# A change to a kernel

A Trainium2 kernel in raw Bass. Each change is traced through the code before it is run; then its result is given, and at the end why.

## The inputs

From the reference program:

~~~python
D_MODEL = 1024
BATCH = 1
SEQ = 512
DEPTH = 1
PLE_DIM = 256
MLA_HEADS = 4
QK_NOPE_DIM = 128
QK_ROPE_DIM = 64
QK_HEAD_DIM = QK_NOPE_DIM + QK_ROPE_DIM
V_HEAD_DIM = 128
Q_LORA_RANK = 256
KV_LORA_RANK = 128
ROPE_THETA = 10000.0
MLA_WIDTH = MLA_HEADS * V_HEAD_DIM
Q_BLOCK = 128
MLSTM_HEADS = 4
MLSTM_HEAD_DIM = 128
MLSTM_WIDTH = MLSTM_HEADS * MLSTM_HEAD_DIM
CONV_WIDTH = 4
CHUNK = 64
D_MIX = MLA_WIDTH + MLSTM_WIDTH
IN_SIZES = (Q_LORA_RANK, KV_LORA_RANK, QK_ROPE_DIM, MLSTM_WIDTH, MLSTM_WIDTH, MLSTM_WIDTH, MLSTM_WIDTH, MLSTM_HEADS, MLSTM_HEADS)
D_IN = sum(IN_SIZES)
D_FF = ((8 * D_MODEL + 3 * 256 - 1) // (3 * 256)) * 256
EPS = 1e-6
DIFF_HEADS = 4
DIFF_HEAD_DIM = 64
DIFF_WIDTH = DIFF_HEADS * 2 * DIFF_HEAD_DIM
FOX_HEADS = 8
FOX_HEAD_DIM = 64
FOX_WIDTH = FOX_HEADS * FOX_HEAD_DIM
MIX_WIDTH = DIFF_WIDTH + FOX_WIDTH
IN_COLS = 3 * DIFF_WIDTH + 3 * FOX_WIDTH + FOX_HEADS
D_FF_2 = 4 * D_MODEL
N_BUCKETS = 32
MAX_DISTANCE = 128
NEG = -1e30
def setup_inputs(seed=0):
    out = dict(first_inputs(seed))
    for name, value in second_inputs(seed + 1).items():
        if name != "x":
            out[name + "_2"] = value
    return out
def setup_inputs(seed=0):
    import zlib
    import numpy as np
    out = dict(_drawn_inputs(seed))
    spreads = {}
    factors = {'q_norm': 4.841,
     'kv_norm': 2.756,
     'conv_b': 14.835,
     'gate_bias_i': 200.0,
     'b_f_2': 48.032,
     'lam_q1_2': 200.0,
     'lam_k1_2': 4.229,
     'lam_q2_2': 120.336,
     'lam_k2_2': 21.592,
     'subln_g_2': 2.743,
     'mlstm_norm': 5.226}
    for name, (base, spread) in spreads.items():
        noise = np.random.default_rng([zlib.crc32(name.encode()), seed]).standard_normal(out[name].shape)
        drawn = base * np.exp(spread * noise) if base else spread * noise
        out[name] = __import__('jax').numpy.asarray(drawn.astype(out[name].dtype))
    for name, factor in factors.items():
        out[name] = (out[name] * factor).astype(out[name].dtype)
    return out
~~~

## The kernel

This version passes the check below. Parts that the changes do not touch are left out, as marked.

~~~python
import math
from contextlib import ExitStack
import numpy as np
import concourse.bass as bass
from concourse import mybir
F32 = mybir.dt.float32
F32R = mybir.dt.float32r
I32 = mybir.dt.int32
ALU = mybir.AluOpType
ACT = mybir.ActivationFunctionType
AXIS_X = mybir.AxisListType.X
P = 128
S = 512
ST = S // P
# ... lines 15 to 19 left out
ML_H, ML_D, ML_W, TAPS = 4, 128, 512, 4
# ... lines 21 to 42 left out
SLAB = 8
# ... lines 44 to 50 left out
GROUP = 4
SLAB0, NSLABS = {}, 0
for _name, _n in PHASES:
    SLAB0[_name] = NSLABS
# ... lines 55 to 74 left out
SPLITS = ([f"mv{t}" for t in range(ST)] + ["r"] + [f"mq{h}" for h in range(4)] + [f"mk{h}" for h in range(4)]
          + ["cq0", "cq1", "ckv", "kpe0", "kpe1", "qpe0", "qpe1"] + [f"v{t}" for t in range(ST)]
          + ["kn0", "qn0", "kn1", "qn1", "kn2", "qn2", "kn3", "qn3", "p0", "p1"]
          + [f"dv{t}" for t in range(ST)] + ["dq0", "dk0"] + [f"bias{h}" for h in range(4)]
          + ["dq1", "dk1", "dq2", "dk2", "dq3", "dk3", "fq0", "fk0", "fq1", "fk1"]
          + [f"fv{t}" for t in range(ST)] + ["ncum", "fq2", "fk2", "fq3", "fk3"])
SPLIT_NO = {name: n for n, name in enumerate(SPLITS)}
# ... lines 82 to 90 stand in the diff
_s = _e = _u = _h = 0
for _name in ATTN:
    SCORE0[_name], EXP0[_name], UNIT0[_name], HEAD0[_name] = _s, _e, _u, _h
    _s += HEADS[_name] * ST * PER_UNIT[_name][0]
    _e += HEADS[_name] * ST * PER_UNIT[_name][1]
    _u += HEADS[_name] * ST
    _h += HEADS[_name]
# ... lines 98 to 111 stand in the diff
def at_head(a, step, lag):
    h = (step - lag) // ST
    return h if step >= lag and (step - lag) % ST == 0 and h < HEADS[a] else None
def first_turn(it):
    return isinstance(it, int) and it == 0
def plan_psum(sem):
    uses, freed = {}, {}
    def use(key, bank, full, free, turns=1, step=0):
        uses[key] = (bank, freed.get(bank), full)
        freed[bank] = (free[0], free[1] + (turns - 1) * step)
    def slab(name, n=0):
        return (sem.slab_used, SLAB0[name] + n + 1)
    def split(name):
        return (sem.operand_lo, SPLIT_NO[name] + 1)
    def stat(name, used, value, bank_of=STAT_BANK):
        n = NORM_NO[name]
        use(("stat", name), bank_of, (sem.stat_ready, n + 1), (sem.root_done, n + 1))
        use(("spread", name), bank_of, (sem.spread_ready, n + 1), (used, value))
    def fill(key):
        if key[:2] in ("kn", "qn"):
            filled = slab({"k": "ukv", "q": "uq"}[key[0]]) if key[2] == "3" else (sem.operand_filled, SPLIT_NO[key] + 1 - SPLIT_NO["kn1"])
# ... lines 133 to 149 stand in the diff
                n = SCORE0[a] + per * u + j
                if a == "ml" and j == 1:
                    free = (sem.gated, u + 1)
                else:
                    free = (sem.exp_done, EXP0[a] + PER_UNIT[a][1] * u + j + 1)
                use(("score", a, u, j), SCORE_BANKS[n % 3], (sem.score_ready, n + 1), free)
            n = UNIT0[a] + u
            use(("pT", a, u), PT_BANKS[n % 2], (sem.pT_ready, n + 1), (sem.pT_lo, n + 1))
# ... lines 158 to 164 stand in the diff
    stat("attn_pre", sem.rstd_copied, 1)
    use("gates1", 4, slab("gates1"), (sem.gate_rows, 2))
    for n, name in enumerate([f"mq{h}" for h in range(4)] + [f"mk{h}" for h in range(4)]):
        use(name, (5, 6, 0, 1, 2, 3, 5, 6)[n], slab(name[:2], int(name[2])), (sem.conv_in, n + 1))
# ... lines 169 to 176 stand in the diff
        use(f"qpe{n}", n, slab("uqpe"), (sem.rope_read, 2 + n // 2))
    for t in range(ST):
        use(f"v{t}", 4 + t, (sem.values_ready, t + 1), split(f"v{t}"))
    use("kn0", 0, (sem.first_head, 1), split("kn0"))
    use("qn0", 1, (sem.first_head, 2), split("qn0"))
    attention("mla")
    for i in range(2):
        use(("out1", i), i, (sem.slab_used, SLAB0["out1"] + i + 1), (sem.sq_done, SQ0["attn_post"] + i + 1), 4, 2)
    stat("attn_post", sem.y_scaled, KD)
    stat("ffn_pre", sem.rstd_copied, 2)
    def glu_free(i):
        return (sem.gate_scaled if i % 2 == 0 else sem.up_scaled, i // 2 + 1)
    for i in range(GROUP):
        use(("first", "glu", i), i, (sem.slab_used, SLAB0["glu"] + GROUP), glu_free(i))
    for i in range(4):
        use(("glu", i), (4, 5, 6, 0)[i], (sem.slab_used, SLAB0["glu"] + i + 1), glu_free(i), KF1 // 2, 2)
    for i in range(2):
        use(("down1", i), i, (sem.slab_used, SLAB0["down1"] + 3 * i + 3), (sem.sq_done, SQ0["ffn_post"] + i + 1), 4, 2)
    stat("ffn_post", sem.y_scaled, 2 * KD)
    for n in range(KD):
        use(f"proj{n}", (2, 3, 4, 5, 6, 0, 1, 2)[n], (sem.slab_used, SLAB0["proj"] + n // 4 + 1), (sem.proj_done, n + 1))
    for i in range(GROUP):
        use(("first", "ple", i), 3 + i, (sem.slab_used, SLAB0["ple"] + GROUP), (sem.ple_sigmoid, i + 1))
    for i in range(2):
        use(("ple", i), i, (sem.slab_used, SLAB0["ple"] + i + 1), (sem.ple_sigmoid, i + 1), 4, 2)
    for t in range(ST):
        use(f"dv{t}", t, slab("dv", 3), split(f"dv{t}"))
    stat("pre_2", sem.rstd_copied, 3)
    for h in range(DF_H):
        use(("bias", h), (4, 5, 6, 4)[h], (sem.bias_ready, h + 1), (sem.bias_row, h + 1))
    for n, name in enumerate(("dq0", "dk0", "dq1")):
        use(name, (5, 6, 4)[n], slab(name), (sem.projected, n + 1))
# ... lines 209 to 231 left out
        self.slab_hi = new("slab_hi")
        self.slab_lo = new("slab_lo")
# ... lines 234 to 262 left out
        self.operand_hi = new("operand_hi")
        self.operand_lo = new("operand_lo")
# ... lines 265 to 271 left out
        self.pT_ready = new("pT_ready")
        self.pT_hi = new("pT_hi")
        self.pT_lo = new("pT_lo")
        self.ctx_ready = new("ctx_ready")
# ... lines 276 to 278 left out
        self.mix_lo = new("mix_lo")
        self.rank_copied = new("rank_copied")
# ... lines 281 to 285 left out
        self.rope_read = new("rope_read")
# ... lines 287 to 298 left out
        self.projected = new("projected")
# ... lines 300 to 318 left out
def build(nc, xT, pT_in, pos_in, cols_in, square_in, onehot_in, relb_in, stream, out):
    scratch = nc.dram_tensor("bias_rows", [DF_H, P, S], F32, kind="Internal").ap()
    with ExitStack() as ctx:
        def sb(name, shape, dt):
            return ctx.enter_context(nc.sbuf_tensor(name, shape, dt))
        h_sb = sb("residual", [P, KD, S], F32)
# ... lines 325 to 331 stand in the diff
        square_r = sb("square_r", [P, 2, P], F32R)
# ... lines 333 to 339 stand in the diff
        sub_gain = sb("sub_gain", [P, 1], F32)
        lam_inv = sb("lam_inv", [P, 1], F32)
        bank = [ctx.enter_context(nc.psum_tensor(f"bank{n}", [P, S], F32)) for n in range(8)]
        ident, mask, ones = square[:, 0], square[:, 1], square[:, 2]
        ident_r, mask_r = square_r[:, 0], square_r[:, 1]
        def t(n):
            return tiles[:, n]
        def ar(n):
            return arena[:, n]
        def col(name, n=0):
            return cols[:, COLS[name] + n:COLS[name] + n + 1]
        sem = Semaphores(lambda name: ctx.enter_context(nc.semaphore(name)))
        uses = plan_psum(sem)
        slab_loaded = [ctx.enter_context(nc.semaphore(f"slab_loaded{n}")) for n in range(2)]
        x_loaded = [ctx.enter_context(nc.semaphore(f"x_loaded{k}")) for k in range(KD)]
        def full(eng, key, it=0, step=0):
            b, _, (filled, value) = uses[key]
            eng.wait_ge(filled, at(value, it, step))
            return bank[b]
        def bias_tile(part, h):
# ... lines 360 to 365 stand in the diff
            if a == "df":
                return (2 * v) % 8
            return v % 4
        def exp_slot(a, v, j):
            if a == "ml":
                return (2 * v) % 4
            if a == "df":
# ... lines 373 to 382 left out
        def _(sp):
# ... lines 384 to 389 left out
            with sp.Fori(1, NSLABS // 2) as it:
                for n in range(2):
                    sp.wait_ge(sem.slab_lo, it * 2 + (n - 1))
                    load(it * 2 + n, n)
            for n in range(NSLABS // 2 * 2, NSLABS):
                sp.wait_ge(sem.slab_lo, n - 1)
# ... lines 396 to 420 left out
        def _(pe):
            def claim(key):
                b, before, _ = uses[key]
# ... lines 424 to 426 left out
            def three(o, ws, xs, first, last):
                pe.matmul(o, ws[0], xs[0], start=first, stop=False)
                pe.matmul(o, ws[0], xs[1], start=False, stop=False)
                return pe.matmul(o, ws[1], xs[0], start=False, stop=last)
            def slab(n, slot, blk, width=P):
                return [w[:, slot, blk * P:blk * P + width] for w in (w_hi, w_lo)]
# ... lines 433 to 442 left out
            def features(key, slot, blk, xs):
                o = claim(key)
                for k, x in enumerate(xs):
                    last = three(o[:, :], slab(0, slot, blk + k), x, k == 0, k == len(xs) - 1)
                return last
            def tokens(key, name, fresh=None):
                for n in range(KD // 2):
                    slot = arrived(name, n)
                    for k in (2 * n, 2 * n + 1):
                        if fresh is not None:
                            u_ready(fresh, k)
                        for i in range(ST):
# ... lines 455 to 457 left out
                            last = three(o[:, :], x, w, k == 0, k == KD - 1)
                    last.then_inc(sem.slab_used, 1)
            def group(keys, name, r):
                for n in range(KD // 2):
                    slot = arrived(name, n)
                    for k in (2 * n, 2 * n + 1):
                        u_ready(r, k)
                        for i, key in enumerate(keys):
                            o = claim(key) if k == 0 else bank[uses[key][0]]
                            last = three(o[:, :], slab(0, slot, (k % 2) * GROUP + i), u(k), k == 0, k == KD - 1)
                    last.then_inc(sem.slab_used, 1)
            def stat(name):
                n = NORM_NO[name]
                o = claim(("stat", name))
                if ADDS[name]:
                    pe.wait_ge(sem.ssum_done, ADD0[name] + ADDS[name])
                else:
                    pe.wait_ge(sem.sq_done, SQ0[name] + 1)
                for i in range(ST):
                    last = pe.matmul(o[:, i:i + 1], t(SSUM)[:, i * P:(i + 1) * P], ones[:, 0:1], start=True, stop=True)
                last.then_inc(sem.stat_ready, 1)
            def spread(name):
                o = claim(("spread", name))
                n = NORM_NO[name]
                pe.wait_ge(sem.rstd_done, n + 1)
                for i in range(ST):
                    last = pe.matmul(o[:, i * P:(i + 1) * P], rstds[:, n, i:i + 1].to_broadcast([P, P]), ident, start=True, stop=True)
                last.then_inc(sem.spread_ready, 1)
            def projection(key):
                features(key, arrived(key), 0, [u(k) for k in range(KD)]).then_inc(sem.slab_used, 1)
            def attention(a, score, values, tail, fill=projection):
# ... lines 489 to 504 stand in the diff
                    v = step - LAG_T
                    if 0 <= v < units:
                        i = v % ST
                        o = claim(("pT", a, v))
                        pe.wait_ge(sem.probs_ready, UNIT0[a] + v + 1)
                        src = PROB + prob_slot(a, v)
# ... lines 511 to 520 stand in the diff
            pe.wait_ge(sem.lambda_product, 1)
            pe.matmul(claim("lambda")[:, 0:2], square[0:DF_D, 2], lam_prod[0:DF_D, :], start=True,
                      stop=True).then_inc(sem.lambda_ready, 1)
            pe.wait_ge(sem.square_cast, 1)
            tokens("mv", "mv", fresh=0)
            stat("attn_pre")
            features("gates1", arrived("gates1"), 0, [u(k) for k in range(KD)]).then_inc(sem.slab_used, 1)
            spread("attn_pre")
            for name in ("mq", "mk"):
                for h in range(ML_H):
                    features(f"{name}{h}", arrived(name, h), 0, [u(k) for k in range(KD)]).then_inc(sem.slab_used, 1)
                    if name == "mk" and h == 0:
                        o = claim("gate_cols")
                        pe.wait_ge(sem.gate_scanned, 1)
                        for n in range(2):
                            for i in range(ST):
                                c = (n * ST + i) * ML_H
                                last = pe.transpose(o[:, c:c + ML_H], tiles[0:ML_H, TMP + n, i * P:(i + 1) * P], square[0:ML_H, 0, 0:ML_H])
                        last.then_inc(sem.gate_cols_ready, 1)
            def ml_score(n, h, i):
                w = (i + 1) * P
                o = claim(("score", "ml", n, 0))
                if i == 0:
                    pe.wait_ge(sem.operand_lo, SPLIT_NO[f"mk{h}"] + 1)
                if n == 0:
                    pe.wait_ge(sem.sel_set, 1)
                sel = arena[0:ML_H, SEL + h // 4, (h % 4) * P:(h % 4 + 1) * P]
                pe.matmul(o[:, 0:w], sel, arena[0:ML_H, ROWS_HI, 0:w], start=True, stop=False)
                pe.matmul(o[:, 0:w], sel, arena[0:ML_H, ROWS_LO, 0:w], start=False, stop=False)
                pe.matmul(o[:, i * P:w], ident_r, mask_r, start=False, stop=True).then_inc(sem.score_ready, 1)
                o = claim(("score", "ml", n, 1))
# ... lines 552 to 559 stand in the diff
            spread("ckv")
            slot = arrived("uqpe")
            pe.wait_ge(sem.operand_lo, SPLIT_NO["cq1"] + 1)
            for n in range(4):
                last = features(f"qpe{n}", slot, 2 * n, [u(0), u(1)])
            last.then_inc(sem.slab_used, 1)
            slot = arrived("ukv")
            pe.wait_ge(sem.operand_lo, SPLIT_NO["ckv"] + 1)
            for i in range(ST):
                x = [part[:, 2, i * P:(i + 1) * P] for part in (u_hi, u_lo)]
                three(claim(f"v{i}")[:, :], x, slab(0, slot, 4, S), True, True).then_inc(sem.values_ready, 1)
# ... lines 571 to 573 left out
            def mla_fill(key):
                h = int(key[2])
                last = features(key, ukv, h, [u(2)]) if key[0] == "k" else features(key, uq, 2 * h, [u(0), u(1)])
                last.then_inc(sem.slab_used if h == MLA_H - 1 else sem.operand_filled, 1)
            def mla_score(n, h, i):
                w = (i + 1) * P
                o = claim(("score", "mla", n, 0))
                if i == 0:
                    pe.wait_ge(sem.operand_lo, SPLIT_NO[f"qn{h}"] + 1)
# ... lines 583 to 588 left out
            def output_projection(name, norm, heads):
                pe.wait_ge(sem.mix_lo, heads)
                def turn(it):
                    for i in range(2):
# ... lines 593 to 597 left out
                        for k in range(KD):
                            last = three(o[:, :], slab(0, slot, k), pair(MIX_HI + k, MIX_LO + k), k == 0, k == KD - 1)
# ... lines 600 to 608 left out
            def glu(it):
                for i in range(4):
# ... lines 611 to 614 left out
                    for k in range(KD):
                        last = three(o[:, :], slab(0, slot, k), u(k), k == 0, k == KD - 1)
# ... lines 617 to 622 left out
            def down1(it):
                for i in range(2):
                    o = None
                    for n in range(3):
# ... lines 627 to 632 left out
                        for k in range(SLAB * n, min(SLAB * n + SLAB, KF1)):
                            if first_turn(it) and i == 0:
                                pe.wait_ge(sem.hidden_lo, k + 1)
                            last = three(o[:, :], slab(0, slot, k % SLAB), pair(k, KF1 + k), k == 0, k == KF1 - 1)
# ... lines 637 to 642 left out
            for n in range(2):
                slot = arrived("proj", n)
                for m in range(4):
                    last = features(f"proj{4 * n + m}", slot, 2 * m, [u(6), u(7)])
# ... lines 647 to 650 left out
            def ple(it):
                for i in range(2):
# ... lines 653 to 657 left out
                    for k in range(KD):
                        last = three(o[:, :], slab(0, slot, k), u(k), k == 0, k == KD - 1)
# ... lines 660 to 708 left out
            for half in range(2):
                first_loop = 0 if half else GROUP // 2
                def up(it, half=half, first_loop=first_loop):
                    for i in range(2):
# ... lines 713 to 717 left out
                        for k in range(KD):
                            last = three(o[:, :], slab(0, slot, k), u(k), k == 0, k == KD - 1)
# ... lines 720 to 725 left out
                def down(it, half=half):
                    for i in range(2):
                        o = None
                        for n in range(2):
                            slot = arrived(f"down_{half}", 2 * i + n, it, 4)
                            if n == 0:
                                key = ("down", half, i)
                                free = sem.half_copied if half == 0 else sem.half_added
# ... lines 734 to 736 left out
                            for k in range(SLAB * n, SLAB * n + SLAB):
                                if first_turn(it) and i == 0:
                                    pe.wait_ge(sem.hidden_lo, KF1 + half * HALF2 + k + 1)
                                last = three(o[:, :], slab(0, slot, k % SLAB), pair(k, HALF2 + k), k == 0, k == HALF2 - 1)
# ... lines 741 to 747 left out
        def _(act):
            def slab_hi(s, it=0, step=0):
                s += 1
                if isinstance(it, int) and at(s, it, step) >= NSLABS:
                    return
                act.wait_ge(slab_loaded[s % 2], at((s // 2 + 1) * 16, it, step // 2 * 16))
                if s >= 2:
                    act.wait_ge(sem.slab_used, at(s - 1, it, step))
                nc.scalar.activation(w_hi[:, s % 2], raw[:, s % 2], ACT.Copy).then_inc(sem.slab_hi, 1)
            def operand_hi(name, dst, src, scale=1.0):
                nc.scalar.activation(dst, src, ACT.Copy, scale=scale).then_inc(sem.operand_hi, 1)
# ... lines 759 to 773 left out
            def pre_hi(r, ready, s, norm=None, gain=None, also=None):
                for k in range(KD):
# ... lines 776 to 778 left out
                    nc.scalar.activation(u_hi[:, k], h_sb[:, k], ACT.Copy, scale=col(gain, k) if gain else 1.0).then_inc(sem.u_hi, 1)
# ... lines 780 to 785 left out
            def rows_of_factors(name):
                nc.scalar.activation(t(RSTD), full(act, ("spread", name))[:, :], ACT.Copy).then_inc(sem.rstd_copied, 1)
# ... lines 788 to 792 left out
            def attention(a, softmax, head, filled=None):
                units = HEADS[a] * ST
                per = PER_UNIT[a][1]
                slots = 4
                for step in range(units + LAG_TAIL):
                    v = step - LAG_EXP
                    if 0 <= v < units:
                        if a != "ml" and v >= slots:
                            act.wait_ge(sem.pT_ready, UNIT0[a] + v - slots + 1)
                        for j in range(per):
                            softmax(v, v // ST, v % ST, j)
                    v = step - LAG_T
                    if 0 <= v < units:
# ... lines 806 to 814 stand in the diff
                        slab_hi(SLAB0[FILLS[a][step]])
                    head(step)
            def softmax_exp(a):
                def run(n, h, i, j):
                    e = EXP0[a] + PER_UNIT[a][1] * n + j
                    w = (i + 1) * P
                    act.wait_ge(sem.negmax_done, e - ML_H * ST + 1)
                    o = bank[uses[("score", a, n, j)][0]]
# ... lines 823 to 835 left out
            nc.scalar.activation(e_row, e_row, ACT.Exp, scale=-1.0).then_inc(sem.act_step, 1)
            act.wait_ge(sem.act_step, 1)
            nc.scalar.activation(l_row, e_row, ACT.Ln, bias=cols[0:ML_H, COLS["one"]:COLS["one"] + 1]).then_inc(sem.gate_log, 1)
# ... lines 839 to 847 left out
            for n in range(8):
# ... lines 849 to 851 left out
                if n >= 2:
                    act.wait_ge(sem.operand_lo, SPLIT_NO["mq0"] + n - 1)
# ... lines 854 to 858 left out
                if n == 5:
# ... lines 860 to 862 left out
                    nc.scalar.activation(exp_m[:, :], o[:, half:2 * half], ACT.Exp, scale=-1.0).then_inc(sem.gate_cols_done, 1)
            convolved(7)
            def ml_filled(key):
                if key == "mo3":
                    for h in range(ML_H):
                        act.wait_ge(sem.gate_in, h + 1)
                        nc.scalar.activation(t(MO + h), t(MO + h), ACT.Sigmoid).then_inc(sem.out_gate, 1)
            def ml_exp(n, h, i, j):
                w = (i + 1) * P
                o = full(act, ("score", "ml", n, 0))
                if n >= 2:
                    act.wait_ge(sem.gated, n - 1)
                nc.scalar.activation(tiles[:, PROB + exp_slot("ml", n, 0), 0:w], o[:, 0:w], ACT.Exp,
                                     bias=neg_m[:, i * ML_H + h:i * ML_H + h + 1]).then_inc(sem.exp_done, 1)
            def normed_head(a, mix, ctx_first):
                def run(step):
# ... lines 879 to 886 stand in the diff
                return run
            def ml_ctx(h):
                o = full(act, ("ctx", "ml", h))
                if h:
                    act.wait_ge(sem.mix_lo, HEAD0["ml"] + h)
# ... lines 892 to 898 stand in the diff
            act.wait_ge(sem.angle_reduced, 1)
# ... lines 900 to 906 stand in the diff
            root("ckv", KV_RANK)
            act.wait_ge(sem.slab_used, SLAB0["kpe"] + 1)
            for n, name in enumerate(("cq0", "cq1", "ckv")):
                act.wait_ge(sem.rank_scaled, n + 1)
                operand_hi(name, u_hi[:, n], t(PROB + n))
            act.wait_ge(sem.rope_added, 1)
            for n in range(2):
                operand_hi(f"kpe{n}", arena[n * ROPE:(n + 1) * ROPE, A_KPE_H], tiles[0:ROPE, TMP])
# ... lines 915 to 930 left out
            def plain_head(a, rows):
                def run(step):
                    h = at_head(a, step, LAG_HEAD)
                    if h is not None:
                        r, tile = rows(h)
                        nc.scalar.activation(arena[r, MIX_HI + tile], full(act, ("ctx", a, h))[r, :], ACT.Copy).then_inc(sem.mix_hi, 1)
# ... lines 937 to 981 left out
            def keep_projection(k):
                for n in range(k + 1 if k else 0, min(k + 2, KD)):
                    act.wait_ge(sem.y_scaled, KD + n + 1)
                    nc.scalar.activation(t(n), full(act, f"proj{n}")[:, :], ACT.Copy).then_inc(sem.proj_done, 1)
            pre_hi(2, lambda k: act.wait_ge(sem.h_done, KD + k + 1), SLAB0["ple"], also=keep_projection)
            def ple(it):
                for i in range(2):
# ... lines 989 to 993 left out
                    nc.scalar.activation(t(TMP + i), o[:, :], ACT.Sigmoid).then_inc(sem.ple_sigmoid, 1)
# ... lines 995 to 997 left out
            slab_hi(SLAB0["dq0"])
            tokens_hi("dv", VH, "pre_2")
            for b in range(DF_H):
                nc.scalar.activation(t(PROB + b), full(act, ("bias", b))[:, :], ACT.Copy).then_inc(sem.bias_row, 1)
            rows_of_factors("pre_2")
            def projected_hi(key):
# ... lines 1004 to 1010 stand in the diff
            slab_hi(SLAB0["dq1"])
            act.wait_ge(sem.bias_loaded, 16)
            for b in range(DF_H):
                operand_hi(f"bias{b}", bias_tile(0, b), tiles[:, MO + b, 0:BIAS_W])
# ... lines 1015 to 1022 left out
            nc.scalar.activation(e_row, e_row, ACT.Exp, scale=-1.0).then_inc(sem.act_step, 1)
# ... lines 1024 to 1078 left out
        def _(dve):
# ... lines 1080 to 1084 left out
            def tt(o, a, b, op):
                return nc.vector.tensor_tensor(o, a, b, op)
            def stt(o, a, s, b, op0, op1, accum_out=None):
                return nc.vector.scalar_tensor_tensor(o, a, s, b, op0, op1, accum_out=accum_out)
            def low(dst, src, hi, scale=1.0):
                if isinstance(scale, float) and scale == 1.0:
                    return tt(dst, src, hi.bitcast(F32), ALU.subtract)
                return stt(dst, src, scale, hi.bitcast(F32), ALU.mult, ALU.subtract)
            def slab_lo(s, it=0, step=0):
                s += 1
                if isinstance(it, int) and at(s, it, step) >= NSLABS:
                    return
                dve.wait_ge(sem.slab_hi, at(s + 1, it, step))
                low(w_lo[:, s % 2], raw[:, s % 2], w_hi[:, s % 2]).then_inc(sem.slab_lo, 1)
            def operand_lo(name, dst, src, hi, scale=1.0):
                dve.wait_ge(sem.operand_hi, SPLIT_NO[name] + 1)
                low(dst, src, hi, scale).then_inc(sem.operand_lo, 1)
# ... lines 1102 to 1140 left out
            def post_norm(name, gain, then=None):
# ... lines 1142 to 1145 left out
                def scaled(k):
                    if k >= 2:
                        dve.wait_ge(sem.h_done, done + k - 1)
                    stt(t(TMP + k % 2), t(k), col(gain, k), factor[:, :], ALU.mult, ALU.mult).then_inc(sem.y_scaled, 1)
                scaled(0)
                for k in range(KD):
# ... lines 1152 to 1154 left out
                    tt(h_sb[:, k], h_sb[:, k], t(TMP + k % 2), ALU.add).then_inc(sem.h_done, 1)
# ... lines 1156 to 1159 left out
            def attention(a, normalise, maxima, head, taken, split=None):
                units = HEADS[a] * ST
                for step in range(units + LAG_TAIL):
                    v = step - LAG_LO
                    if 0 <= v < units:
# ... lines 1165 to 1172 stand in the diff
                    if maxima and step < units:
                        maxima(step)
                    if step - 1 in FILLS[a] and split:
                        split(FILLS[a][step - 1])
                    if step in FILLS[a] and a != "mla":
                        slab_lo(SLAB0[FILLS[a][step]])
# ... lines 1179 to 1241 left out
            tt(r, r, a, ALU.subtract).then_inc(sem.r_done, 1)
            dve.wait_ge(sem.r_done, 1)
            link(nc.vector.tensor_tensor_scan(m, r, r, 0.0, ALU.max, ALU.max))
            tt(bm, m, a, ALU.add).then_inc(sem.gate_scanned, 1)
# ... lines 1246 to 1251 left out
            for n in range(8):
# ... lines 1253 to 1259 left out
                tt(o, z[:, :], t(RSTD), ALU.mult).then_inc(sem.conv_in, 1)
# ... lines 1261 to 1263 left out
                for d in range(1, TAPS):
                    ins = stt(acc[:, d:S], o[:, 0:S - d], col("conv_w", (TAPS - 1 - d) * 8 + n), acc[:, d:S], ALU.mult, ALU.add)
                    if d < TAPS - 1:
                        link(ins)
                ins.then_inc(sem.conv_done, 1)
            convolved(7)
            def rank(key):
# ... lines 1271 to 1280 stand in the diff
                    tt(t(MO + h), z[:, :], t(RSTD), ALU.mult).then_inc(sem.gate_in, 1)
            dve.wait_ge(sem.gate_cols_done, 1)
            def ml_gate(step, units):
                v = step - LAG_NORM
                if not 0 <= v < units:
# ... lines 1286 to 1291 left out
                if v >= 2:
                    dve.wait_ge(sem.pT_ready, UNIT0["ml"] + v - 1)
                p = tiles[:, PROB + prob_slot("ml", v), 0:w]
                stt(p, o[:, 0:w], 1.0, tiles[:, PROB + exp_slot("ml", v, 0), 0:w], ALU.mult, ALU.mult,
                    accum_out=rowsum[:, e:e + 1]).then_inc(sem.gated, 1)
                dve.wait_ge(sem.gated, v + 1)
                den, least, inv = (x[:, c:c + 1] for x, c in ((rowsum, e), (exp_m, i * ML_H + h), (rowinv, e)))
                link(stt(inv, den, -1.0, least, ALU.mult, ALU.max))
                link(tt(inv, inv, den, ALU.max))
                link(nc.vector.reciprocal(inv, inv))
                nc.vector.tensor_scalar(p, p, rowinv[:, e:e + 1], None, ALU.mult).then_inc(sem.probs_ready, 1)
            def mix_low(a, h, r, tile, src):
# ... lines 1304 to 1323 stand in the diff
            link(nc.vector.tensor_copy(turns_, t(POS).bitcast(I32)))
            link(nc.vector.tensor_scalar(ang, turns_, col("inv_freq"), None, ALU.mult))
            magic = 1.5 * 2.0 ** 23
            link(nc.vector.tensor_scalar(turns_, ang, 1.0 / (2.0 * math.pi), magic, ALU.mult, ALU.add))
# ... lines 1328 to 1330 left out
            part3 = 2.0 * math.pi - part1 - part2
            for part in (part1, part2, part3):
                link(stt(ang, turns_, -part, ang, ALU.mult, ALU.add))
            bound = float(np.float32(3.1415925))
# ... lines 1335 to 1342 stand in the diff
            dve.wait_ge(sem.rank_copied, 2)
            for n in range(2):
                stt(t(PROB + n), t(PROB + n), col("q_norm", n), factor[:, :], ALU.mult, ALU.mult).then_inc(sem.rank_scaled, 1)
            dve.wait_ge(sem.rope_tables, 1)
            o = full(dve, "kpe")
            low_rows, high_rows = slice(0, ROPE), slice(ROPE, P)
            link(tt(tiles[low_rows, TMP], o[low_rows, :], tiles[low_rows, COS], ALU.mult))
            tt(tiles[low_rows, TMP + 1], o[high_rows, :], tiles[high_rows, SIN], ALU.mult).then_inc(sem.rope_read, 1)
            dve.wait_ge(sem.rope_read, 1)
            link(tt(tiles[low_rows, TMP], tiles[low_rows, TMP], tiles[low_rows, TMP + 1], ALU.add))
            tt(tiles[low_rows, TMP], tiles[low_rows, TMP], tiles[low_rows, RSTD], ALU.mult).then_inc(sem.rope_added, 1)
            factor = rstd("ckv")
            dve.wait_ge(sem.rank_copied, 3)
            stt(t(PROB + 2), t(PROB + 2), col("kv_norm"), factor[:, :], ALU.mult, ALU.mult).then_inc(sem.rank_scaled, 1)
# ... lines 1357 to 1361 left out
            for n in range(2):
                o, swapped = full(dve, f"qpe{2 * n}"), full(dve, f"qpe{2 * n + 1}")
                dve.wait_ge(sem.operand_lo, SPLIT_NO["qpe0" if n else "kpe1"] + 1)
                link(tt(t(TMP), o[:, :], t(COS), ALU.mult))
                tt(t(TMP + 1), swapped[:, :], t(SIN), ALU.mult).then_inc(sem.rope_read, 1)
                dve.wait_ge(sem.rope_read, 2 + n)
                tt(t(TMP), t(TMP), t(TMP + 1), ALU.add).then_inc(sem.rope_added, 1)
# ... lines 1369 to 1386 left out
                        mix_low(a, h, r, tile, bank[uses[("ctx", a, h)][0]][r, :])
# ... lines 1388 to 1437 left out
            def ple(m):
# ... lines 1439 to 1442 left out
                tt(gate, gate, t(m), ALU.mult).then_inc(sem.ple_scaled, 1)
                dve.wait_ge(sem.ple_scaled, m + 1)
                tt(h_sb[:, m], h_sb[:, m], gate, ALU.add).then_inc(sem.h_done, 1)
# ... lines 1446 to 1448 left out
                pre_lo(k, 3, SLAB0["dv"], "pre_2", "ln_attn_pre_2")
            slab_lo(SLAB0["dq0"])
            tokens_lo("dv", VH, VL, "pre_2")
            have_factors(3)
# ... lines 1453 to 1466 stand in the diff
            projected("dk0")
            projected_lo("dk0")
            slab_lo(SLAB0["dq1"])
            for b in range(DF_H):
                operand_lo(f"bias{b}", bias_tile(1, b), tiles[:, MO + b, 0:BIAS_W], bias_tile(0, b))
            projected("dq1")
            projected_lo("dq1")
            def differential(v, e, w):
                p0, p1 = (tiles[:, PROB + exp_slot("df", v, j), 0:w] for j in range(2))
                link(tt(lam_inv[:, :], rowinv[:, e + 1:e + 2], lam[:, :], ALU.mult))
                link(nc.vector.tensor_scalar(p1, p1, lam_inv[:, 0:1], None, ALU.mult))
                return stt(p0, p0, rowinv[:, e:e + 1], p1, ALU.mult, ALU.subtract)
            def df_head(step):
                h = at_head("df", step, LAG_HEAD)
                if h is not None:
# ... lines 1482 to 1500 stand in the diff
            c = COLS["b_f_2"]
            o = full(dve, "gates2")
            link(tt(f, o[rows, :], tiles[rows, RSTD], ALU.mult))
            nc.vector.tensor_scalar(f, f, cols[rows, c:c + 1], None, ALU.add).then_inc(sem.forget_row, 1)
# ... lines 1505 to 1672 left out
~~~

## The check

Each version is built for the chip and then run in the instruction-level simulator with its race detector on. The run must end, and the outputs must be finite and agree with the reference within bounds. A version can fail by a data race, a semaphore race, a deadlock, NaN or inf, wrong values, a read of memory that it has not written, or a refusal by the build. The simulator fills memory that was never written with NaN and refuses most reads of bytes that still belong to an earlier tile.

## Change 1, to the kernel above

~~~diff
--- before.py
+++ after.py
@@ -82,9 +82,9 @@
 ATTN = ["ml", "mla", "df", "fx"]
 HEADS = {"ml": ML_H, "mla": MLA_H, "df": DF_H, "fx": FX_H}
 PER_UNIT = {"ml": (2, 1), "mla": (1, 1), "df": (2, 2), "fx": (1, 1)}
-FILLS = {"ml": {0: "mo0", 1: "mo1", 2: "mo2", 3: "mo3", 16: "cq0", 20: "cq1"},
+FILLS = {"ml": {0: "mo0", 1: "mo1", 2: "mo2", 3: "mo3", 16: "cq0", 17: "cq1", 18: "ckv", 19: "kpe"},
          "mla": {0: "kn1", 1: "qn1", 3: "kn2", 4: "qn2", 6: "kn3", 7: "qn3"},
-         "df": {0: "dk1", 1: "dq2", 2: "dk2", 3: "dq3", 4: "dk3", 5: "fq0", 6: "fk0", 8: "fq1", 12: "fk1"},
+         "df": {0: "dk1", 1: "dq2", 2: "dk2", 3: "dq3", 4: "dk3", 5: "fq0", 6: "fk0", 8: "fq1", 9: "fk1"},
          "fx": {0: "fq2", 1: "fk2", 2: "fq3", 3: "fk3"}}
 PROJECTED = ["dq0", "dk0", "dq1", "dk1", "dq2", "dk2", "dq3", "dk3", "fq0", "fk0", "fq1", "fk1", "fq2", "fk2", "fq3", "fk3"]
 SCORE0, EXP0, UNIT0, HEAD0 = {}, {}, {}, {}
@@ -98,14 +98,14 @@
 NEXP = _e
 LAG_EXP, LAG_NORM, LAG_T, LAG_LO, LAG_PV = 1, 2, 3, 4, 5
 LAG_HEAD = LAG_PV + ST
-LAG_TAIL = LAG_HEAD
+LAG_TAIL = LAG_HEAD + 2
+PAIR_START, PAIR_COLS = (0, 3 * P), 11 * P
 MIX_HI, MIX_LO, SET = 0, 8, 16
 QH, QL, KH, KL, VH, VL, ROWS_HI, ROWS_LO, SEL, BIAS = (SET + n for n in (0, 4, 8, 12, 16, 20, 24, 25, 26, 24))
 A_QPE_H, A_QPE_L, A_KH, A_KL, A_KPE_H, A_KPE_L, A_VH, A_VL = (SET + n for n in (8, 10, 12, 16, 20, 21, 22, 26))
 ARENA = SET + 30
-PROB, MO, TMP, SSUM, SQ, SPARE, RSTD, NTILES = 0, 4, 8, 10, 11, 13, 14, 15
+PROB, MO, TMP, SSUM, SQ, RSTD, NTILES = 0, 4, 8, 10, 11, 13, 14
 COS, SIN, POS = 4, 5, 6
-Z_SLOTS = (TMP, SPARE)
 GEMM_BANKS, SCORE_BANKS, PT_BANKS, CTX_BANKS, STAT_BANK = (0, 1, 2, 3), (0, 1, 2), (3, 4), (5, 6), 7
 def at(n, it, per):
     return it * per + n
@@ -133,17 +133,15 @@
             use(key, STAT_BANK, filled, split(key))
         elif key[:2] == "mo":
             use(key, STAT_BANK, slab(key), (sem.gate_in, int(key[2]) + 1))
-        elif key[:2] == "cq":
-            use(key, STAT_BANK, slab(key), (sem.rank_copied, int(key[2]) + 1))
         else:
             use(key, STAT_BANK, slab(key), (sem.projected, PROJECTED.index(key) + 1))
     def attention(a, tail=None):
         per, _ = PER_UNIT[a]
         for step in range(HEADS[a] * ST + LAG_TAIL):
-            if tail and at_head(a, step, LAG_HEAD) is not None:
-                h = at_head(a, step, LAG_HEAD)
+            if tail and at_head(a, step, LAG_HEAD + 1) is not None:
+                h = at_head(a, step, LAG_HEAD + 1)
                 stat(f"{a}{h}", sem.head_normed, tail + h)
-            if step in FILLS[a]:
+            if step in FILLS[a] and step < HEADS[a] * ST:
                 fill(FILLS[a][step])
         for u in range(HEADS[a] * ST):
             for j in range(per):
@@ -158,7 +156,7 @@
             if u % ST == ST - 1:
                 n = HEAD0[a] + u // ST
                 free = {"ml": (sem.sq_done, SQ0.get(f"ml{u // ST}", 0) + 1), "df": (sem.ctx_scaled, u // ST + 1)}
-                use(("ctx", a, u // ST), CTX_BANKS[n % 2], (sem.ctx_ready, UNIT0[a] + u + 1), free.get(a, (sem.mix_lo, n + 1)))
+                use(("ctx", a, u // ST), CTX_BANKS[n % 2], (sem.ctx_ready, (UNIT0[a] + u + 1) // 2), free.get(a, (sem.mix_lo, n + 1)))
     use("lambda", 0, (sem.lambda_ready, 1), (sem.lambda_exp, 1))
     for t in range(ST):
         use(f"mv{t}", t, slab("mv", 3), split(f"mv{t}"))
@@ -169,8 +167,9 @@
         if n == 4:
             use("gate_cols", 4, (sem.gate_cols_ready, 1), (sem.gate_cols_done, 1))
     attention("ml", 1)
-    use("ckv", 2, slab("ckv"), (sem.rank_copied, 3))
-    use("kpe", 3, slab("kpe"), (sem.rope_read, 1))
+    for n, name in enumerate(("cq0", "cq1", "ckv")):
+        use(name, n, slab(name), (sem.rank_copied, n + 1))
+    use("kpe", 0, slab("kpe"), (sem.rope_read, 1))
     stat("cq", sem.rank_scaled, 2)
     stat("ckv", sem.rank_scaled, 3, 6)
     for n in range(4):
@@ -325,7 +324,7 @@
         u_hi, u_lo = sb("u_hi", [P, KD, S], F32R), sb("u_lo", [P, KD, S], F32R)
         arena = sb("arena", [P, ARENA, S], F32R)
         tiles = sb("tiles", [P, NTILES, S], F32)
-        probsT = sb("probsT", [P, 2, 2, S], F32R)
+        probsT = sb("probsT", [P, 2, PAIR_COLS], F32R)
         raw = sb("raw_slab", [P, 2, SLAB * P], F32)
         w_hi, w_lo = sb("w_hi", [P, 2, SLAB * P], F32R), sb("w_lo", [P, 2, SLAB * P], F32R)
         square = sb("square", [P, 3, P], F32)
@@ -333,7 +332,7 @@
         cols = sb("cols", [P, NCOLS], F32)
         negmax = sb("negmax", [P, NEXP], F32)
         rowsum = sb("rowsum", [P, NEXP], F32)
-        rowinv = sb("rowinv", [P, NEXP], F32)
+        rowinv = negmax
         roots, rstds = sb("roots", [P, len(NORMS), ST], F32), sb("rstds", [P, len(NORMS), ST], F32)
         neg_m, exp_m = sb("neg_m", [P, ML_H * ST], F32), sb("exp_m", [P, ML_H * ST], F32)
         lam_prod, lam_exp, lam = sb("lam_prod", [P, 2], F32), sb("lam_exp", [P, 2], F32), sb("lam", [P, 1], F32)
@@ -360,6 +359,15 @@
             flat = arena[:, BIAS:BIAS + 6].rearrange("p t n -> p (t n)")
             at_ = (part * DF_H + h) * BIAS_W
             return flat[:, at_:at_ + BIAS_W]
+        def transposed(part, i):
+            start, n = PAIR_START[i // 2], i // 2 * 2 + 2
+            if i == 0:
+                return probsT[:, part, 0:P].rearrange("p (j q) -> p j q", q=P)
+            if i == 1:
+                return probsT[:, part, P:3 * P].rearrange("p (j q) -> p j q", q=P)
+            return probsT[:, part, start:start + n * 2 * P].rearrange("p (j q) -> p j q", q=2 * P)[:, 0:i + 1, i % 2 * P:(i % 2 + 1) * P]
+        def by_key_tile(o, w):
+            return o[:, 0:w].rearrange("p (j q) -> p j q", q=P)
         def prob_slot(a, v):
             if a == "ml":
                 return (2 * v + 1) % 4
@@ -489,16 +497,31 @@
                 units = HEADS[a] * ST
                 for step in range(units + LAG_TAIL):
                     v = step - LAG_PV
-                    if 0 <= v < units:
+                    if 0 <= v < units and v % 2:
                         h, i = v // ST, v % ST
                         b, before, _ = uses[("ctx", a, h)]
-                        if i == 0 and before:
+                        if i == 1 and before:
                             pe.wait_ge(*before)
-                        n = UNIT0[a] + v
-                        pe.wait_ge(sem.pT_lo, n + 1)
-                        for j in range(i + 1):
-                            x = [probsT[:, n % 2, part, j * P:(j + 1) * P] for part in range(2)]
-                            last = three(bank[b][:, i * P:(i + 1) * P], values(h, j), x, j == 0, j == i)
+                        pe.wait_ge(sem.pT_lo, UNIT0[a] + v + 1)
+                        both, alone = bank[b][:, (i - 1) * P:(i + 1) * P], bank[b][:, i * P:(i + 1) * P]
+                        for j in (0, i, *range(1, i)):
+                            c = PAIR_START[i // 2] + j * 2 * P
+                            w = values(h, j)
+                            if j == i:
+                                c += P if i > 1 else 0
+                                x = [probsT[:, part, c:c + P] for part in range(2)]
+                                three(alone, w, x, False, False)
+                            else:
+                                x = [probsT[:, part, c:c + 2 * P] for part in range(2)]
+                                pe.matmul(both, w[0], x[0], start=j == 0, stop=False)
+                            if j == 0:
+                                first_w, first_x = w, x
+                                continue
+                            if j < i:
+                                pe.matmul(both, w[0], x[1], start=False, stop=False)
+                                pe.matmul(both, w[1], x[0], start=False, stop=False)
+                        pe.matmul(both, first_w[0], first_x[1], start=False, stop=False)
+                        last = pe.matmul(both, first_w[1], first_x[0], start=False, stop=True)
                         last.then_inc(sem.ctx_ready, 1)
                     if step < units:
                         score(step, step // ST, step % ST)
@@ -511,10 +534,10 @@
                         for j in range(i + 1):
                             last = pe.transpose(o[:, j * P:(j + 1) * P], tiles[:, src, j * P:(j + 1) * P], ident)
                         last.then_inc(sem.pT_ready, 1)
-                    if tail and at_head(a, step, LAG_HEAD) is not None:
-                        stat(f"{a}{at_head(a, step, LAG_HEAD)}")
                     if tail and at_head(a, step, LAG_HEAD + 1) is not None:
-                        spread(f"{a}{at_head(a, step, LAG_HEAD + 1)}")
+                        stat(f"{a}{at_head(a, step, LAG_HEAD + 1)}")
+                    if tail and at_head(a, step, LAG_HEAD + 3) is not None:
+                        spread(f"{a}{at_head(a, step, LAG_HEAD + 3)}")
                     if step in FILLS[a]:
                         fill(FILLS[a][step])
             pe.wait_ge(sem.square_loaded, 16)
@@ -552,8 +575,6 @@
                 three(o[:, 0:w], pair(QH + h, QL + h, cols_=slice(i * P, w)), pair(KH + h, KL + h, cols_=slice(0, w)),
                       True, True).then_inc(sem.score_ready, 1)
             attention("ml", ml_score, lambda h, j: pair(VH + j, VL + j, cols_=slice(h * P, (h + 1) * P)), True)
-            projection("ckv")
-            projection("kpe")
             stat("cq")
             stat("ckv")
             spread("cq")
@@ -806,9 +827,9 @@
                         n = UNIT0[a] + v
                         w = (v % ST + 1) * P
                         o = full(act, ("pT", a, v))
-                        if n >= 2:
-                            act.wait_ge(sem.ctx_ready, n - 1)
-                        nc.scalar.activation(probsT[:, n % 2, 0, 0:w], o[:, 0:w], ACT.Copy).then_inc(sem.pT_hi, 1)
+                        if n >= 4:
+                            act.wait_ge(sem.ctx_ready, n // 2 - 1)
+                        nc.scalar.activation(transposed(0, v % ST), by_key_tile(o, w), ACT.Copy).then_inc(sem.pT_hi, 1)
                     if step - 1 in FILLS[a]:
                         filled(FILLS[a][step - 1])
                     if step in FILLS[a] and a != "mla":
@@ -879,8 +900,10 @@
                     h = at_head(a, step, LAG_HEAD)
                     if h is not None:
                         ctx_first(h)
+                    h = at_head(a, step, LAG_HEAD + 1)
+                    if h is not None:
                         root(f"{a}{h}", P, "eps" if a == "ml" else "eps_down")
-                    h = at_head(a, step, LAG_HEAD + 2)
+                    h = at_head(a, step, LAG_HEAD + 4)
                     if h is not None:
                         act.wait_ge(sem.head_normed, (0 if a == "ml" else ML_H) + h + 1)
                         nc.scalar.activation(ar(MIX_HI + mix + h), t(TMP + 1), ACT.Copy).then_inc(sem.mix_hi, 1)
@@ -892,7 +915,6 @@
                 nc.scalar.activation(t(SQ + h % 2), o[:, :], ACT.Copy)
                 square_into(f"ml{h}", 0, o[:, :])
             attention("ml", ml_exp, normed_head("ml", 4, ml_ctx), ml_filled)
-            slab_hi(SLAB0["ckv"])
             for n in range(2):
                 act.wait_ge(sem.rank_copied, n + 1)
                 square_into("cq", n, t(PROB + n))
@@ -900,7 +922,6 @@
             nc.scalar.activation(t(SIN), t(POS), ACT.Sin, scale=col("sign"))
             act.wait_ge(sem.angle_abs, 1)
             nc.scalar.activation(t(COS), t(POS + 1), ACT.Sin, scale=-1.0, bias=col("half_pi")).then_inc(sem.rope_tables, 1)
-            slab_hi(SLAB0["kpe"])
             root("cq", Q_RANK)
             act.wait_ge(sem.rank_copied, 3)
             square_into("ckv", 0, t(PROB + 2))
@@ -1004,7 +1025,7 @@
                 n, h = PROJECTED.index(key), int(key[2])
                 scale = {"dq": DF_SCALE, "fq": FX_SCALE}.get(key[:2], 1.0)
                 act.wait_ge(sem.projected, n + 1)
-                operand_hi(key, ar((QH if key[1] == "q" else KH) + h), t(Z_SLOTS[n % 2]), scale)
+                operand_hi(key, ar((QH if key[1] == "q" else KH) + h), t(TMP), scale)
             projected_hi("dq0")
             slab_hi(SLAB0["dk0"])
             projected_hi("dk0")
@@ -1165,8 +1186,8 @@
                         n = UNIT0[a] + v
                         w = (v % ST + 1) * P
                         dve.wait_ge(sem.pT_hi, n + 1)
-                        low(probsT[:, n % 2, 1, 0:w], bank[uses[("pT", a, v)][0]][:, 0:w],
-                            probsT[:, n % 2, 0, 0:w]).then_inc(sem.pT_lo, 1)
+                        low(transposed(1, v % ST), by_key_tile(bank[uses[("pT", a, v)][0]], w),
+                            transposed(0, v % ST)).then_inc(sem.pT_lo, 1)
                     normalise(step, units)
                     if step - 1 in FILLS[a] and taken:
                         taken(FILLS[a][step - 1])
@@ -1271,10 +1292,10 @@
                 n = ("cq0", "cq1", "ckv").index(key)
                 tt(t(PROB + n), full(dve, key)[:, :], t(RSTD), ALU.mult).then_inc(sem.rank_copied, 1)
             def ml_taken(key):
-                if key[:2] == "cq":
-                    dve.wait_ge(sem.pT_ready, UNIT0["ml"] + ML_H * ST - (0 if key == "cq1" else 1))
+                if key[0] == "c":
+                    dve.wait_ge(sem.pT_ready, UNIT0["ml"] + ML_H * ST - (key == "cq0"))
                     rank(key)
-                else:
+                elif key[0] == "m":
                     h = int(key[2])
                     z = full(dve, key)
                     dve.wait_ge(sem.operand_lo, SPLIT_NO["mk3"] + 1)
@@ -1304,20 +1325,19 @@
                 dve.wait_ge(sem.mix_hi, HEAD0[a] + h + 1)
                 low(arena[r, MIX_LO + tile], src, arena[r, MIX_HI + tile]).then_inc(sem.mix_lo, 1)
             def ml_head(step):
-                h = at_head("ml", step, LAG_HEAD + 1)
+                h = at_head("ml", step, LAG_HEAD + 2)
                 if h is not None:
                     inverse_root(f"ml{h}")
-                h = at_head("ml", step, LAG_HEAD + 2)
+                h = at_head("ml", step, LAG_HEAD + 3)
                 if h is not None:
                     factor = rstd(f"ml{h}")
                     link(stt(t(TMP), t(SQ + h % 2), col("mlstm_norm", h), factor[:, :], ALU.mult, ALU.mult))
                     dve.wait_ge(sem.out_gate, h + 1)
                     tt(t(TMP + 1), t(TMP), t(MO + h), ALU.mult).then_inc(sem.head_normed, 1)
-                h = at_head("ml", step, LAG_HEAD + 3)
+                h = at_head("ml", step, LAG_HEAD + 4)
                 if h is not None:
                     mix_low("ml", h, slice(0, P), 4 + h, t(TMP + 1))
             attention("ml", ml_gate, None, ml_head, ml_taken)
-            slab_lo(SLAB0["ckv"])
             add_square("cq", 1)
             dve.wait_ge(sem.pos_loaded, 16)
             ang, turns_ = t(POS), t(POS + 1)
@@ -1335,8 +1355,6 @@
             nc.vector.tensor_scalar(ang, ang, bound, -bound, ALU.min, ALU.max).then_inc(sem.angle_reduced, 1)
             dve.wait_ge(sem.angle_reduced, 1)
             stt(turns_, ang, -1.0, ang, ALU.mult, ALU.max).then_inc(sem.angle_abs, 1)
-            rank("ckv")
-            slab_lo(SLAB0["kpe"])
             inverse_root("cq")
             inverse_root("ckv")
             factor = rstd("cq")
@@ -1453,14 +1471,14 @@
             def projected(key):
                 n = PROJECTED.index(key)
                 o = full(dve, key)
-                if n >= 2:
-                    dve.wait_ge(sem.operand_lo, SPLIT_NO[PROJECTED[n - 2]] + 1)
-                tt(t(Z_SLOTS[n % 2]), o[:, :], t(RSTD), ALU.mult).then_inc(sem.projected, 1)
+                if n:
+                    dve.wait_ge(sem.operand_lo, SPLIT_NO[PROJECTED[n - 1]] + 1)
+                tt(t(TMP), o[:, :], t(RSTD), ALU.mult).then_inc(sem.projected, 1)
             def projected_lo(key):
                 n, h = PROJECTED.index(key), int(key[2])
                 scale = {"dq": DF_SCALE, "fq": FX_SCALE}.get(key[:2], 1.0)
                 hi, lo = (QH, QL) if key[1] == "q" else (KH, KL)
-                operand_lo(key, ar(lo + h), t(Z_SLOTS[n % 2]), ar(hi + h), scale)
+                operand_lo(key, ar(lo + h), t(TMP), ar(hi + h), scale)
             projected("dq0")
             projected_lo("dq0")
             slab_lo(SLAB0["dk0"])
@@ -1482,19 +1500,19 @@
                     o = full(dve, ("ctx", "df", h))
                     link(nc.vector.tensor_scalar(t(SQ + h % 2), o[:, :], DOWN, CLAMP, ALU.mult, ALU.min))
                     nc.vector.tensor_scalar(t(SQ + h % 2), t(SQ + h % 2), -CLAMP, None, ALU.max).then_inc(sem.ctx_scaled, 1)
-                h = at_head("df", step, LAG_HEAD + 1)
+                h = at_head("df", step, LAG_HEAD + 2)
                 if h is not None:
                     inverse_root(f"df{h}")
-                h = at_head("df", step, LAG_HEAD + 2)
+                h = at_head("df", step, LAG_HEAD + 3)
                 if h is not None:
                     factor = rstd(f"df{h}")
                     stt(t(TMP + 1), t(SQ + h % 2), sub_gain[:, 0:1], factor[:, :], ALU.mult, ALU.mult).then_inc(sem.head_normed, 1)
-                h = at_head("df", step, LAG_HEAD + 3)
+                h = at_head("df", step, LAG_HEAD + 4)
                 if h is not None:
                     mix_low("df", h, slice(0, P), h, t(TMP + 1))
             attention("df", softmax("df", differential), row_maxima("df"), df_head, projected, projected_lo)
             slab_lo(SLAB0["gates2"])
-            dve.wait_ge(sem.ctx_ready, UNIT0["fx"])
+            dve.wait_ge(sem.ctx_ready, UNIT0["fx"] // 2)
             set_selectors()
             rows = slice(0, FX_H)
             a, l, f, zero = tiles[rows, PROB + 1], tiles[rows, PROB + 2], tiles[rows, PROB + 3], tiles[rows, SQ]
~~~

### Trace

1. The hunks in order.
 - Constants: FILLS moves cq0, cq1, ckv and kpe to ml steps 16-19 and fk1 to df step 9; LAG_TAIL becomes 11; pair constants are added; SPARE is dropped, so RSTD=13 and NTILES=14.
 - plan_psum: the cq branch is removed, stats are planned at LAG_HEAD+1, fills are planned only below `units`, ctx_ready is halved, and cq0/cq1/ckv/kpe take banks 0, 1, 2, 0.
 - SBUF: probsT becomes [P, 2, 1408]; rowinv aliases negmax; helpers `transposed` and `by_key_tile` are added.
 - PE: PV runs per pair of query tiles; stat moves to lag 10 and spread to lag 12; the two projections after ml are removed.
 - ACT: the probsT write waits `n // 2 - 1`; root moves to lag 10 and the mix_hi copy to lag 13; the slab_hi calls for ckv/kpe are removed; projected_hi reads TMP.
 - DVE: low on the new layout; rank in ml_taken; ml/df head lags 11, 12, 13; slab_lo and rank calls removed; projected uses TMP only; the ctx_ready wait is halved.

2. Pair layout. Unit i=0 fills columns 0:P, i=1 fills P:3P (keys 0, 1), i=2 fills the first halves of 256-column blocks from 3P, and i=3 the second halves, ending at 11P=1408. For i=1, j=0 reads 0:2P and j=1 reads 2P:3P. For i=3, j=0, 1, 2 read from 3P, 5P, 7P, and j=3 reads `c = 3P+6P+P` = 10P:11P. The column never written, the i=2 half of block 3 (9P:10P), is never read. Each product receives three terms, the j=0 pair's last two at the end.

3. Could start=True harm the first pair of a head? The Trainium skill's PSUM page says such a matmul clears bits over the bank but leaves the data. Pair 0 is already complete when pair 1 starts, and the `alone` matmul finds its bits set by j=0 on both halves. The sums hold.

4. Does probsT reuse hold? Unit n waits `ctx_ready >= n//2 - 1`. For n=4 that is 1, the pair (0, 1) in the same columns; for n=15 it is 6, pair (10, 11), against the current pair (14, 15). Pair 5 completes as the sixth increment, and 5 = 7-2, so the slot is right. PE issues PV for v'=n-3 (n even) at step n+2, ahead of ACT's step n+3. The DVE low write follows through pT_hi. No cycle here.

5. Does ctx_ready counting agree? UNIT0 is 0, 16, 32, 48, all even; head h needs (4h+4)/2 increments. The fx wait becomes 24, the number of pairs before fx. Printed users match.

6. Does rowinv = negmax lose a bias? For ml no maxima are written (`e - ML_H * ST + 1`). For the others, the reciprocal needs the sum produced by the exp that read negmax, so the read precedes it. The lines of `softmax` that wait are left out; the printed ones show nothing against it.

7. Projection scratch in TMP: projected(n) waits operand_lo for n-1, which itself waits operand_hi, so both readers are done. For n=1, `projected_lo("dq0")` is earlier on DVE. At df step 10 fk1 is projected and split before fx's fq2. TMP+1 stays with the df head. Closed.

8. cq/ckv fills. cq0 in bank 0 claims after exp_done 16, cq1 in bank 1 after gated 16, both produced by ACT step 16 and DVE step 17. rank("cq0") waits pT_ready 15, PE step 17; rank("cq1") and rank("ckv") wait 16, PE step 18. PROB+1 held unit 14's probabilities and is read before that. PE step 18 needs pT_lo 14 from DVE step 17. Nothing circular.

9. Space: probsT grows 3072 bytes, tiles shrink 2048, rowinv gives back 384, net +640. Large buffers come to 16384 (h) + 32768 (u) + 94208 (arena) + 28672 (tiles) + 11264 (probsT) + 8192 (raw) + 16384 (w) + 2560 (squares) = 210432 of about 212992, leaving 2560. negmax and rowsum take 768 of it and neg_m/exp_m 128. NCOLS and the number of NORMS are left out, so the exact total cannot be formed; nothing printed shows an overflow.

10. Head pipeline in ml with the new lags. ACT: ctx_first(h) at step 9+4h, root at 10+4h, mix_hi at 13+4h. PE: stat 10+4h, spread 12+4h. DVE: inverse_root 11+4h, head_normed 12+4h, mix_low 13+4h. For one head alone each stage follows its producer. Bank 7 also closes: stat h+1 at 14+4h waits head_normed of h at 12+4h.

11. What happens where two heads meet? At step 13, at_head with lag 9 gives h=1 and with lag 13 gives h=0. `run` executes `ctx_first(h)` first, then root, then the mix_hi copy. ctx_first(1) is ml_ctx(1), whose unchanged line is `if h: act.wait_ge(sem.mix_lo, HEAD0["ml"] + h)`, a wait for mix_lo >= 1.

12. Who raises mix_lo to 1? mix_low("ml", 0) on DVE at step 13: `dve.wait_ge(sem.mix_hi, HEAD0[a] + h + 1)`, that is mix_hi >= 1. The first mix_hi increment is the ACT copy `nc.scalar.activation(ar(MIX_HI + mix + h), t(TMP + 1), ...)` for head 0, in ACT's step 13 behind ctx_first(1). ACT therefore waits on DVE, which waits on an ACT instruction queued later. The sequencer blocks at the wait, so the copy never issues.

13. Could another increment open it? The printed mix_lo increment is only in mix_low, and the output projection and ctx bank frees count it per head, so head 0 supplies value 1. Before the change mix_hi for head 0 sat at lag 11, step 11, and mix_low at step 12, both ahead of ctx_first(1) at step 13. Moving them by two and one steps removed that margin.

14. The df path: its ctx_first lies in left-out lines; it is not needed, as ml comes first.

15. Weighing: layout, counts, scratch and bank planning close. The cycle between ACT and DVE at ml step 13 is met on every schedule, before mla begins. The forecast is that the run stops in a deadlock in the first attention.

Verdict before the run: it deadlocks (chance of passing: 4 in 100).

### Result

The version deadlocked.

~~~text
DeadlockException: Deadlock detected!
simulate(): machine quiescent with 22 timeline(s) still parked — deadlock:
  core 0 I-111: parked on SemWait { wait: SyncWait { sync_type: semaphore, id: 147, ant_name: Some("mix_lo"), wait_mode: sem_ge_imm, wait_value: Some(4), wait_reg: None }, receive_overhead_ns: 8 }
  core 0 I-5452: parked on SemWait { wait: SyncWait { sync_type: semaphore, id: 147, ant_name: Some("mix_lo"), wait_mode: sem_ge_imm, wait_value: Some(1), wait_reg: None }, receive_overhead_ns: 8 }
  core 0 I-7472: parked on SemWait { wait: SyncWait { sync_type: semaphore, id: 146, ant_name: Some("mix_hi"), wait_mode: sem_ge_imm, wait_value: Some(1), wait_reg: None }, receive_overhead_ns: 7 }
  core 0 I-822: parked on SemWait { wait: SyncWait { sync_type: semaphore, id: 138, ant_name: Some("gated"), wait_mode: sem_ge_imm, wait_value: Some(13), wait_reg: None }, receive_overhead_ns: 29 }
[cut]
~~~

## Trying a fix

Steps 11 and 12 found this fault. I-5452, parked on mix_lo 1, matches ctx_first(1); I-7472, parked on mix_hi 1, matches mix_low for head 0. The repair must issue head 0's copy first, so `run` takes its LAG_HEAD + 4 block first. The message is cut.

~~~diff
--- before.py
+++ after.py
@@ -898,4 +898,8 @@
             def normed_head(a, mix, ctx_first):
                 def run(step):
+                    h = at_head(a, step, LAG_HEAD + 4)
+                    if h is not None:
+                        act.wait_ge(sem.head_normed, (0 if a == "ml" else ML_H) + h + 1)
+                        nc.scalar.activation(ar(MIX_HI + mix + h), t(TMP + 1), ACT.Copy).then_inc(sem.mix_hi, 1)
                     h = at_head(a, step, LAG_HEAD)
                     if h is not None:
@@ -904,8 +908,4 @@
                     if h is not None:
                         root(f"{a}{h}", P, "eps" if a == "ml" else "eps_down")
-                    h = at_head(a, step, LAG_HEAD + 4)
-                    if h is not None:
-                        act.wait_ge(sem.head_normed, (0 if a == "ml" else ML_H) + h + 1)
-                        nc.scalar.activation(ar(MIX_HI + mix + h), t(TMP + 1), ACT.Copy).then_inc(sem.mix_hi, 1)
                 return run
             def ml_ctx(h):
~~~

At step 13 the copy of head 0 needs only `head_normed` 1 from DVE step 12. It lets `mix_low` run, and then ctx_first(1) may pass; steps 17 and 21 follow the same order. The df heads share `run`, and `ctx_scaled` precedes `mix_low` on DVE, so no printed wait closes a new cycle. Counts and space stay as they were. The left-out df context code and the unrun pair layout remain the risk. Chance of passing: 82 in 100.

The patched version passed the check.

The pass confirms the order in `normed_head` and, in the simulator, the rest of the change; no hunk was tested alone, and the patched version was not run on a chip. The patch cures the fault. "The repair must issue" overstates: the `mix_lo` wait in `ml_ctx` may be another place to mend, but part of what it guards lies in left-out lines. In df, head h+1's context work now queues behind head h's `head_normed` wait.

## Why change 1 failed

The rule is that an engine's queue issues in order, so a wait must not stand ahead of an instruction on which its own increment depends. It comes from the semaphore waits of `ml_ctx` and `mix_low` taken together with the order of the blocks in `run`. Before the change the copy ran at step 11 and `mix_low` at step 12, which protected the wait at step 13. By the code, each engine's queue waits on the other's later work, so a chip would hang too (not run).

The trace in hindsight. Steps 11 and 12 decided it, and step 13's margins recount. Step 1 only counts `cq0` among the fills that move, though it stood at ml step 16 before the change too. Step 9 could not complete the space sum, because NCOLS and the number of NORMS are left out; the patched version, whose only difference is the order of the blocks in `run`, settles that the space fits. Its pass also supports, in the simulator, the `negmax` alias of step 6, which rested on left-out lines of `softmax`, and the df path that step 14 left unexamined.

To carry over. When a software pipeline's stages move to later lags, compare each new lag difference with the per-head period of four steps: a wait on the previous head's last stage must not precede, in the same engine's order, an instruction that stage depends on.
